# A change to a kernel

A Trainium2 kernel in raw Bass. Each change is traced through the code before it is run; then its result is given, and at the end why.

## The inputs

From the reference program:

~~~python
D_MODEL = 1024
BATCH = 1
SEQ = 256
DEPTH = 1
MEM_LEN = 256
DA_HEADS = 4
DA_HEAD_DIM = 64
DA_V_DIM = 2 * DA_HEAD_DIM
DA_QK_WIDTH = DA_HEADS * 2 * DA_HEAD_DIM
DA_WIDTH = DA_HEADS * DA_V_DIM
RW_HEADS = 4
RW_HEAD_DIM = 64
RW_WIDTH = RW_HEADS * RW_HEAD_DIM
RW_DECAY_LORA = 64
RW_AAA_LORA = 64
RW_GATE_LORA = 128
RW_COLS = 3 * RW_WIDTH + RW_DECAY_LORA + RW_AAA_LORA + RW_GATE_LORA
MEM_HEADS = 4
MEM_HEAD_DIM = 64
MEM_WIDTH = MEM_HEADS * MEM_HEAD_DIM
D_MIX = DA_WIDTH + RW_WIDTH + MEM_WIDTH
D_IN = 2 * DA_QK_WIDTH + DA_WIDTH + RW_COLS + MEM_WIDTH
Q_BLOCK = 128
N_GROUPS = 4
EXPERTS_PER_GROUP = 4
N_EXPERTS = N_GROUPS * EXPERTS_PER_GROUP
TOP_K_IN_GROUP = 2
D_EXPERT = 512
RMS_EPS = 1e-6
RW_GN_EPS = 64e-5
MASK_VALUE = -1e30
DEPTH_2 = 2
HEAD_DIM = 64
N_HEADS = D_MODEL // HEAD_DIM
A_HEADS = N_HEADS // 2
A_BRANCHES = ((128, 1), (512, 4), (2048, 16))
B_HEADS = N_HEADS - A_HEADS
B_Q_RANK = D_MODEL // 4
IDX_HEADS = 8
IDX_DIM = 32
TOPK_MAX = 256
def setup_inputs(seed=0):
    out = dict(first_inputs(seed))
    for name, value in second_inputs(seed + 1).items():
        if name != "x":
            out[name + "_2"] = value
    return out
def setup_inputs(seed=0):
    import zlib
    import numpy as np
    out = dict(_drawn_inputs(seed))
    spreads = {}
    factors = {'da_lambda_q2': 2.722,
     'da_lambda_k2': 22.514,
     'rw_w2': 22.561,
     'rw_k_k': 23.313,
     'rw_k_a': 3.92,
     'rw_gn_w': 18.435,
     'rw_gn_b': 29.231,
     'mem_norm': 7.357,
     'mem_q_norm': 7.652,
     'mem_k_norm': 8.0,
     'b_group_router': 15.965,
     'b_expert_router': 30.75,
     'final_g_2': 23.823,
     'hyb_cq_g_2': 49.007,
     'swa_sinks_2': 11.321,
     'da_q_norm': 8.0,
     'da_k_norm': 5.717,
     'da_lambda_q1': 46.376,
     'da_lambda_k1': 64.0,
     'da_subln': 6.274,
     'ffn_norm': 6.031,
     'norm_g_2': 2.695,
     'rel_bias_table_2': 3.867}
    for name, (base, spread) in spreads.items():
        noise = np.random.default_rng([zlib.crc32(name.encode()), seed]).standard_normal(out[name].shape)
        drawn = base * np.exp(spread * noise) if base else spread * noise
        out[name] = jnp.asarray(drawn.astype(out[name].dtype))
    for name, factor in factors.items():
        out[name] = (out[name] * factor).astype(out[name].dtype)
    return out
~~~

## The kernel

This version passes the check below. Parts that the changes do not touch are left out, as marked.

~~~python
from contextlib import ExitStack
import numpy as np
import concourse.bass as bass
from concourse import mybir
F32 = mybir.dt.float32
F32R = mybir.dt.float32r
I32 = mybir.dt.int32
ALU = mybir.AluOpType
ACT = mybir.ActivationFunctionType
AX = mybir.AxisListType
P = 128
S = 256
T = S // P
D = 1024
KD = D // P
HD = 64
SLOT_TILES = 3
SLOT = KD * SLOT_TILES * P
GU = 2 * KD * P
PIECES = {"a": (0, GU // 2), "b": (GU // 2, GU), "d": (GU, SLOT)}
BIG = 1e30
GONE = -3e38
D_FF, D_EXPERT, N_EXPERTS = 2816, 512, 16
FF_TILES = D_FF // P
EXPERT_TILES = D_EXPERT // P
MOE_TILES = N_EXPERTS * EXPERT_TILES
GROUPS = 4
GROUP_TILES = MOE_TILES // GROUPS
N_RW, N_QKV, N_MEM, N_OUT, N_HYB, N_SWA = 3, 5, 2, 3, 8, 4
# ... lines 30 to 42 left out
N_SLOTS = FFD0 + FF_TILES
PCOL = {}
# ... lines 45 to 48 left out
PCOLS = sum(n for _, n in PCOL.values())
PROW = {}
for _name, _n in (("gn_w", 256), ("gn_b", 256), ("final_g", 1024), ("b_router", 20), ("sinks", 16)):
    PROW[_name] = sum(n for _, n in PROW.values()), _n
PROWS = sum(n for _, n in PROW.values())
SMALLW = {}
for _name, _n in (("w2a2", 256), ("g2", 256), ("wq", 1536), ("router", 160)):
    SMALLW[_name] = sum(n for _, n in SMALLW.values()), _n
SMALLWS = sum(n for _, n in SMALLW.values())
LEVELS = (1, 2, 4, 8, 16, 32, 64)
CONSTS = {}
# ... lines 60 to 63 left out
CONSTW = sum(n for _, n in CONSTS.values())
DA_SLOPES = [2.0 ** (-8.0 * (h + 1) / 4) for h in range(4)]
KAPPA = float(np.exp(-0.5))
LAM_INIT = 0.8 - 0.6
RMS_EPS = 1e-6
TOP_ROUNDS = S // 4 // 8
RW_GN_EPS = 64e-5
def block_program(nc, wstream, x_in, mem_in, pos_in, pos_cols_in, pcol_in, prow_in, smallw_in, const_in, table_in, bias_lookup_in,
                  bias_dram, out):
    ctx = ExitStack()
    with ctx:
        def sb(name, shape, dt=F32):
            return ctx.enter_context(nc.sbuf_tensor(name, shape, dt))
        sems = {}
        def S_(name):
            if name not in sems:
                sems[name] = ctx.enter_context(nc.semaphore(name))
            return sems[name]
        raw = sb("raw", [P, 2, SLOT])
        w_hi = sb("w_hi", [P, 2, SLOT], F32R)
        w_lo = sb("w_lo", [P, 2, SLOT], F32R)
        xT_hi = sb("xT_hi", [P, KD, S], F32R)
        xT_lo = sb("xT_lo", [P, KD, S], F32R)
        h_hi = sb("h_hi", [P, 2, S], F32R)
# ... lines 88 to 98 left out
        ps = ctx.enter_context(nc.psum_tensor("ps", [P, 8, 512], F32))
        def at(kb, *shape):
            n = int(np.prod(shape))
            o = int(kb * 256)
            assert o + n <= arena_kb * 256
            v = arena[:, o:o + n]
            names = "abcd"[:len(shape)]
            if len(shape) > 1:
                v = v.rearrange(f"p ({' '.join(names)}) -> p {' '.join(names)}", **dict(zip(names[1:], shape[1:])))
            return v
        def part(table, of, name):
            o, n = table[name]
            return of[:, o:o + n]
        def pc(name):
            return part(PCOL, pcol, name)
        def pr(name):
            return part(PROW, prow, name)
        def cst(name):
            return part(CONSTS, const, name)
        def sw(name):
            return part(SMALLW, smallw, name)
        ident = cst("ident")
        taken = [0]
        def stats(n):
            o = taken[0]
            taken[0] += n
            assert taken[0] <= 256
            return stat[:, o:o + n]
# ... lines 127 to 156 left out
        RW_BASE = 32
# ... lines 158 to 189 left out
        rt_taken = [0]
        def rts(*shape):
            n = int(np.prod(shape))
            o = rt_taken[0]
            rt_taken[0] += n
            v = at(4, 1024)[:, o:o + n]
            return v if len(shape) == 1 else v.rearrange("p (a b) -> p a b", b=shape[1])
        rt_l, rt_em = rts(T, 20), rts(T, 16)
        rt_gm, rt_gx, rt_gs, rt_one = rts(T), rts(T, 4), rts(T), rts(T, 4)
# ... lines 199 to 216 left out
        def n_dest(view, c):
            return lambda t, w: view[:, t, c:c + w]
# ... lines 219 to 281 left out
        DA_UNITS = 8
        def g_of(i):
            return pc("norm_g")[:, 8 * i:8 * i + 8]
# ... lines 285 to 297 left out
        def plus(value, i, per):
            return value if i is None else i * per + value
        def ff_loop(eng, tile, tiles, unroll=None):
            unroll = unroll or (EXPERT_TILES if tiles == MOE_TILES else 2)
            tile(0)
            tile(1)
            with eng.Fori(0, (tiles - 4) // unroll) as i:
                for j in range(unroll):
                    tile(2 + j, i, unroll)
            tile(tiles - 2)
            tile(tiles - 1)
        def group_tiles(eng, tile, flush):
            for g in range(GROUPS):
                ff_loop(eng, lambda f, i=None, per=0: tile(g, f, i, per), GROUP_TILES, EXPERT_TILES)
                if g % 2:
                    flush(g)
# ... lines 314 to 316 left out
            def load(part_, slot, n, i=None):
                lo, hi = PIECES[part_]
                src = wstream[n, :, lo:hi] if i is None else wstream[bass.ds(2 * i + n, 1), :, lo:hi].rearrange(
                    "o p n -> (o p) n")
                if n >= 2:
                    sp.wait_ge(S_(f"hi_{part_}"), plus(n - 1, i, 2))
                    sp.wait_ge(S_(f"lo_{part_}"), plus(n - 1, i, 2))
                sp.dma_start(raw[:, slot, lo:hi], src).then_inc(S_(f"raw_{part_}{slot}"), 16)
# ... lines 325 to 343 left out
            def inverse_rms(i):
                pool.wait_ge(S_("ssq_ready"), i + 1)
                if i:
                    pool.wait_ge(S_("xs_ready"), i)
                    pool.wait_ge(S_("xs1_ready"), i)
                nc.gpsimd.tensor_scalar(meansq, ssq, RMS_EPS, None, ALU.add).then_inc(S_("meansq_ready"), 1)
                pool.wait_ge(S_("meansq_ready"), i + 1)
                nc.gpsimd.tensor_tensor(rstd, meansq, minus_half, ALU.pow).then_inc(S_("rstd_ready"), 1)
# ... lines 352 to 398 left out
        def _(act):
            step = [0]
            def link(ins):
                step[0] += 1
                ins.then_inc(S_("act_step"), 1)
                act.wait_ge(S_("act_step"), step[0])
            def split_hi(n, part_, i=None, per=0):
                slot = n % 2
                lo, hi = PIECES[part_]
                if n >= 2:
                    act.wait_ge(S_(f"{part_}_used"), plus(n - 1, i, per))
                act.wait_ge(S_(f"raw_{part_}{slot}"), plus(16 * (n // 2 + 1), i, 8 * per))
                nc.scalar.activation(w_hi[:, slot, lo:hi], raw[:, slot, lo:hi], ACT.Copy).then_inc(
                    S_(f"hi_{part_}"), 1)
# ... lines 413 to 432 left out
            def norm(c, wait=None):
                n = norms[c]
                if n["norm"]:
                    if c:
                        act.wait_ge(S_("xs_ready"), normed[c])
                    for t in range(T):
                        act.wait_ge(S_(wait[0]), wait[1] + t if wait[0] == "y_added" else wait[1])
                        ins = nc.scalar.activation(scaled[:, t, :], n["src"][:, t, :], ACT.Square,
                                                   scale=D ** -0.5, accum_out=ssq[:, t:t + 1])
                    ins.then_inc(S_("ssq_ready"), 1)
                    act.wait_ge(S_("rstd_ready"), normed[c] + 1)
                    nc.scalar.activation(scaled[:, 1, :], n["src"][:, 1, :], ACT.Copy, scale=rstd[:, 1:2]).then_inc(
                        S_("xs1_ready"), 1)
                for q in range(4):
                    act.wait_ge(S_("tr_ready"), 4 * c + q + 1)
                    for k in (2 * q, 2 * q + 1):
                        ins = nc.scalar.activation(xT_hi[:, k, :], ps[:, 4 + q, S * (k % 2):S * (k % 2) + S],
                                                   ACT.Copy, scale=n["gain"][:, k:k + 1])
                    ins.then_inc(S_("xt_hi"), 1)
            def exp_unit(u):
                un = units[u]
                w = un["nk"] * P
                act.wait_ge(S_("att_max"), u + 1)
                for m in range(2):
                    ins = nc.scalar.activation(se[:, u % 4, m, 0:w], se[:, u % 4, m, 0:w], ACT.Exp,
                                               bias=nmax[:, u % 4, m:m + 1], accum_out=den[:, u % 8, m:m + 1])
                if un["kind"] == "c":
                    ins = nc.scalar.activation(esink[:, u % 8], nsink[:, u % 4], ACT.Exp)
                ins.then_inc(S_("att_exp"), 1)
            def evac_unit(u):
                un = units[u]
                nb = un["nk"] * (1 if un["kind"] == "da" else 2)
                act.wait_ge(S_("att_tr"), u + 1)
                if u >= 2:
                    act.wait_ge(S_("att_pv"), u - 1)
                nc.scalar.activation(pt[:, u % 2, 0:nb].rearrange("p b t -> p (b t)"), ps[:, 4 + u % 2, 0:nb * P],
                                     ACT.Copy).then_inc(S_("att_pt"), 1)
            def attention(u0, u1):
                for i in range(u0, u1 + 3):
                    if i < u1:
                        exp_unit(i)
                    if u0 <= i - 2 < u1:
                        evac_unit(i - 2)
            def feed_forward(n0, tiles, f0):
                def tile(f, i=None, per=0):
                    n = n0 + f
                    if n + 1 < N_SLOTS:
                        split_hi(n + 1, "a", i, per)
                        split_hi(n + 1, "b", i, per)
                    act.wait_ge(S_("b_used"), plus(n + 1, i, per))
                    if f0 + f >= 2:
                        act.wait_ge(S_("h_ready"), plus(f0 + f - 1, i, per))
                    nc.scalar.activation(silu[:, f % 2, :], ps[:, 4 + f % 2, 0:S], ACT.Silu).then_inc(
                        S_("silu_ready"), 1)
                    if n + 1 < N_SLOTS:
                        split_hi(n + 1, "d", i, per)
                ff_loop(act, tile, tiles)
            def gather(pair):
                for q in range(4):
                    act.wait_ge(S_("pick_psum"), 4 * pair + q + 1)
                    for k in (2 * q, 2 * q + 1):
                        ins = nc.scalar.activation(xT_hi[:, k, :], ps[:, 4 + q, S * (k % 2):S * (k % 2) + S],
                                                   ACT.Copy, scale=norms[3]["gain"][:, k:k + 1])
                    ins.then_inc(S_("pick_hi"), 1)
            def experts_by_group():
# ... lines 498 to 502 left out
                def h_hi_part(F, i=None, per=0):
                    b = F % 2
                    act.wait_ge(S_("ht_psum"), plus(F + 1, i, per))
                    if F >= 2:
                        act.wait_ge(S_("d_used"), plus(MOE0 + F - 1, i, per))
                    nc.scalar.activation(h_hi[:, b, 0:P], ps[:, 6 + b, 0:P], ACT.Copy).then_inc(S_("ht_hi"), 1)
                def evac(g):
                    act.wait_ge(S_("d_used"), MOE0 + GROUP_TILES * (g + 1))
                    nc.scalar.activation(y_grp[:, g, :], ps[:, 2 * (g % 2):2 * (g % 2) + 2, :].rearrange(
                        "p b s -> p (b s)"), ACT.Copy).then_inc(S_("y_grp_ready"), 1)
                def tile(g, f, i, per):
                    F = GROUP_TILES * g + f
# ... lines 515 to 527 left out
                def flush(g):
                    h_hi_part(GROUP_TILES * (g + 1) - 1)
                    evac(g)
                    if g == 1:
                        gather(1)
# ... lines 533 to 682 left out
        def _(dve):
            step = [0]
            tt, ts, stt = nc.vector.tensor_tensor, nc.vector.tensor_scalar, nc.vector.scalar_tensor_tensor
            def link(ins):
                step[0] += 1
                ins.then_inc(S_("dve_step"), 1)
                dve.wait_ge(S_("dve_step"), step[0])
            def split_lo(n, part_, i=None, per=0):
                slot = n % 2
                lo, hi = PIECES[part_]
                dve.wait_ge(S_(f"hi_{part_}"), plus(n + 1, i, per))
                tt(w_lo[:, slot, lo:hi], raw[:, slot, lo:hi], w_hi[:, slot, lo:hi].bitcast(F32), ALU.subtract
                   ).then_inc(S_(f"lo_{part_}"), 1)
            def proj(n, residual=False):
                if n + 1 < N_SLOTS:
                    for part_ in PIECES:
                        split_lo(n + 1, part_)
                if residual:
                    dve.wait_ge(S_("d_used"), n + 1)
                    pair, n_first, places = psum_places(n)
                    w = len(places) * P
                    c = places[0][1][2]
                    for t in range(T):
                        ins = tt(x_res[:, t, c:c + w], ps[:, pair + t, 0:w], x_res[:, t, c:c + w], ALU.add)
                    ins.then_inc(S_("evacuated"), 1)
            def norm(c):
                n = norms[c]
                if n["norm"]:
                    dve.wait_ge(S_("rstd_ready"), normed[c] + 1)
                    ts(scaled[:, 0, :], n["src"][:, 0, :], rstd[:, 0:1], None, ALU.mult).then_inc(S_("xs_ready"), 1)
                for q in range(4):
                    dve.wait_ge(S_("xt_hi"), 4 * c + q + 1)
                    for k in (2 * q, 2 * q + 1):
                        ins = stt(xT_lo[:, k, :], ps[:, 4 + q, S * (k % 2):S * (k % 2) + S], n["gain"][:, k:k + 1],
                                  xT_hi[:, k, :].bitcast(F32), ALU.mult, ALU.subtract)
                    ins.then_inc(S_("xt_lo"), 1)
            def max_unit(u):
# ... lines 720 to 742 left out
            def combine_unit(u):
                w, r = units[u]["nk"] * P, u % 4
                dve.wait_ge(S_("att_exp"), u + 1)
                link(nc.vector.reciprocal(rden[:, u % 2], den[:, u % 8]))
                link(tt(nlam1, rden[:, u % 2, 1:2], nlam, ALU.mult))
                link(ts(se[:, r, 0, 0:w], se[:, r, 0, 0:w], rden[:, u % 2, 0:1], None, ALU.mult))
                stt(se[:, r, 0, 0:w], se[:, r, 1, 0:w], nlam1, se[:, r, 0, 0:w], ALU.mult, ALU.add).then_inc(
                    S_("att_comb"), 1)
# ... lines 751 to 764 left out
            def attention(u0, u1, rounds=()):
                for i in range(u0, u1 + 4):
                    if i < u1:
                        max_unit(i)
                    if u0 <= i - 1 < u1 and units[i - 1]["kind"] == "da":
                        combine_unit(i - 1)
                    for r in rounds[2 * (i - u0):2 * (i - u0) + 2] if i < u1 else rounds[2 * (u1 - u0):]:
                        top_round(*r)
                    if i >= u1:
                        rounds = ()
                    if u0 <= i - 4 < u1:
                        out_unit(i - 4)
            def top_round(t, r):
                w = P * (t + 1)
                s_ = sc[:, t, 0:w]
                src = s_ if r == 0 else scw[:, 0:w]
                link(nc.vector.max(m8, src))
                link(nc.vector.match_replace(scw[:, 0:w], m8, src, GONE))
                if r == TOP_ROUNDS - 1:
                    link(tt(smask[:, t, 0:w], scw[:, 0:w], s_, ALU.is_equal))
                    ts(smask[:, t, 0:w], smask[:, t, 0:w], -BIG, None, ALU.mult).then_inc(S_("key_mask"), 1)
# ... lines 786 to 815 left out
            def gather(pair):
                for q in range(4):
                    dve.wait_ge(S_("pick_hi"), 4 * pair + q + 1)
                    for k in (2 * q, 2 * q + 1):
                        ins = stt(xT_lo[:, k, :], ps[:, 4 + q, S * (k % 2):S * (k % 2) + S],
                                  norms[3]["gain"][:, k:k + 1], xT_hi[:, k, :].bitcast(F32), ALU.mult, ALU.subtract)
                    ins.then_inc(S_("pick_lo"), 1)
            def experts_by_group():
# ... lines 824 to 830 left out
                def h_lo_part(F, i=None, per=0):
                    b = F % 2
                    dve.wait_ge(S_("ht_hi"), plus(F + 1, i, per))
                    tt(h_lo[:, b, 0:P], ps[:, 6 + b, 0:P], h_hi[:, b, 0:P].bitcast(F32), ALU.subtract).then_inc(
                        S_("h_ready"), 1)
                def tile(g, f, i, per):
                    F = GROUP_TILES * g + f
# ... lines 838 to 854 left out
                def flush(g):
                    h_lo_part(GROUP_TILES * (g + 1) - 1)
                    if g == 1:
                        gather(1)
# ... lines 859 to 938 left out
                    def masked(dst, bank, a, mask):
                        src = ps[:, bank, :].rearrange("p (j a t) -> p j a t", j=2, a=2)[:, :, a, :]
                        return tt(dst[:, u, :], src, cst(mask).unsqueeze(1).broadcast_to([P, 2, P]), ALU.mult)
# ... lines 942 to 965 left out
            for c in range(T):
                dve.wait_ge(S_("rw_rhs"), c + 1)
                for i in range(2):
                    ins = nc.vector.tensor_copy(rhs_sb[:, i:4:2, :], ps[:, i, 0:2 * HD].rearrange("p (j e) -> p j e", j=2))
                ins.then_inc(S_("rhs_ready"), 1)
                dve.wait_ge(S_("rw_u"), c + 1)
                ts(u_sb, ps[:, 2, 0:4 * HD].rearrange("p (h e) -> p h e", h=4), -1.0, None, ALU.mult).then_inc(
                    S_("u_ready"), 1)
                if c == 0:
                    dve.wait_ge(S_("rw_state"), 1)
                    for j in range(2):
                        for i in range(2):
                            o = slice(HD * i, HD * i + HD)
                            ins = ts(s0[o, j, :], ps[o, 3, HD * (2 * j + i):HD * (2 * j + i) + HD], fac[o, j:j + 1], None,
                                     ALU.mult)
                    ins.then_inc(S_("s0_ready"), 1)
                dve.wait_ge(S_("rw_out"), c + 1)
                for i in range(2):
                    ins = nc.vector.tensor_copy(y_sb[:, c, i:4:2, :], ps[:, 4 + i, 0:2 * HD].rearrange("p (j e) -> p j e", j=2))
                ins.then_inc(S_("rw_y_out"), 1)
            dve.wait_ge(S_("rw_y_out"), T)
            ys = y_sb.rearrange("p t h e -> p (t h) e")
            y2 = y_sq.rearrange("p t h e -> p (t h) e")
            m_, v2_ = rw_st[:, 0:8], rw_st2[:, 0:8]
            link(nc.vector.tensor_reduce(m_, ys, AX.X, ALU.add))
            link(ts(m_, m_, 1.0 / HD, None, ALU.mult))
            link(tt(ys, ys, m_.unsqueeze(2).broadcast_to([P, 8, HD]), ALU.subtract))
            link(tt(y2, ys, ys, ALU.mult))
            nc.vector.tensor_reduce(v2_, y2, AX.X, ALU.add).then_inc(S_("rw_var"), 1)
            dve.wait_ge(S_("rw_gnstd"), 1)
            link(nc.vector.reciprocal(rw_st2[:, 8:16], rw_st[:, 8:16]))
            link(tt(ys, ys, rw_st2[:, 8:16].unsqueeze(2).broadcast_to([P, 8, HD]), ALU.mult))
            yt = y_sb.rearrange("p t h e -> p t (h e)")
            dve.wait_ge(S_("prow_loaded"), 16)
            link(tt(yt, yt, pr("gn_w").unsqueeze(1).broadcast_to([P, T, S]), ALU.mult))
            tt(y2, v_tok.rearrange("p t (h e) -> p (t h) e", h=4),
               rk_sum.rearrange("p t h -> p (t h)").unsqueeze(2).broadcast_to([P, 8, HD]), ALU.mult)
            link(tt(yt, yt, pr("gn_b").unsqueeze(1).broadcast_to([P, T, S]), ALU.add))
            link(tt(ys, ys, y2, ALU.add))
            dve.wait_ge(S_("vec_stored"), 32)
            tt(mixed[:, :, 512:768], yt, g_tok, ALU.mult).then_inc(S_("rw_y"), 1)
            for n in range(QKV0, MEM0):
                proj(n)
            norm(1)
            for n in range(MEM0, OUT0):
                proj(n)
            dve.wait_ge(S_("pos_loaded"), 32)
            for t in range(T):
                nc.vector.tensor_copy(dist[:, t, :], posi[:, 0:S])
            link(nc.vector.tensor_copy(posc, posi[:, S:S + T]))
            for t in range(T):
                stt(dist[:, t, :], dist[:, t, :], posc[:, t:t + 1], cst("causal")[:, S * t:S * t + S], ALU.subtract,
                    ALU.add)
            dve.wait_ge(S_("evacuated"), evac_until(OUT0 - 1))
            qk2 = qk.rearrange("p a t c -> p (a t c)")
            sq2 = sq_buf.rearrange("p a t c -> p (a t c)")
            link(tt(sq2, qk2, qk2, ALU.mult))
            link(nc.vector.tensor_reduce(hss[:, 0:32], sq2.rearrange("p (g e) -> p g e", e=HD), AX.X, ALU.add))
            mk = mkv[:, :, 0:S]
            tt(sq_buf[:, 0, :, 0:S], qm, qm, ALU.mult)
            link(tt(sq_buf[:, 1, :, 0:S], mk, mk, ALU.mult))
            for a in range(2):
                ins = nc.vector.tensor_reduce(hss[:, 32 + 8 * a:40 + 8 * a].rearrange("p (t g) -> p t g", t=T),
                                              sq_buf[:, a, :, 0:S].rearrange("p t (g e) -> p t g e", e=HD), AX.X, ALU.add)
            ins.then_inc(S_("head_ss"), 1)
            dve.wait_ge(S_("head_std"), 1)
            link(nc.vector.reciprocal(hrs, hss))
            qkg = qk2.rearrange("p (g e) -> p g e", e=HD)
            tt(qkg, qkg, hrs[:, 0:32].unsqueeze(2).broadcast_to([P, 32, HD]), ALU.mult).then_inc(S_("qk_scaled"), 1)
            for v, o in ((qm, 32), (mk, 40)):
                for t in range(T):
                    vg = v[:, t, :].rearrange("p (g e) -> p g e", e=HD)
                    ins = tt(vg, vg, hrs[:, o + 4 * t:o + 4 * t + 4].unsqueeze(2).broadcast_to([P, 4, HD]), ALU.mult)
            ins.then_inc(S_("qk_scaled"), 1)
            attention(*ATT1)
            dve.wait_ge(S_("att_out"), ATT1[1])
            o_da = mixed[:, :, 0:512]
            link(tt(sq_buf[:, 0], o_da, o_da, ALU.mult))
            nc.vector.tensor_reduce(hss[:, 0:8], sq_buf[:, 0].rearrange("p t (g e) -> p (t g) e", e=P), AX.X, ALU.add
                                    ).then_inc(S_("head_ss"), 1)
            dve.wait_ge(S_("head_std"), 2)
            link(nc.vector.reciprocal(hrs[:, 0:8], hss[:, 0:8]))
            for t in range(T):
                vg = mixed[:, t, 0:512].rearrange("p (g e) -> p g e", e=P)
                ins = tt(vg, vg, hrs[:, 4 * t:4 * t + 4].unsqueeze(2).broadcast_to([P, 4, P]), ALU.mult)
            ins.then_inc(S_("mixed_ready"), 1)
            norm(2)
            for n in range(OUT0, MOE0):
                proj(n, residual=True)
            norm(3)
            dve.wait_ge(S_("logits_psum"), 1)
            nc.vector.tensor_copy(rt_lt[0:20, :], ps[0:20, 3, 0:S]).then_inc(S_("logits"), 1)
            dve.wait_ge(S_("route_psum"), 1)
            for t in range(T):
                ins = tt(rt_l[:, t, :], ps[:, t, 0:20], pr("b_router"), ALU.add)
            link(ins)
            grp, exps = rt_l[:, :, 0:4], rt_l[:, :, 4:20]
            def wide(v, n):
                return v.unsqueeze(2).broadcast_to([P, T, n])
            desc4, desc16 = (cst(f"desc{n}").rearrange("p (t n) -> p t n", t=T) for n in (4, 16))
            link(nc.vector.tensor_reduce(rt_gm, grp, AX.X, ALU.max))
            tt(rt_gx, grp, wide(rt_gm, 4), ALU.subtract)
            link(tt(rt_one, grp, wide(rt_gm, 4), ALU.is_equal))
            link(tt(rt_one, rt_one, desc4, ALU.mult))
            link(nc.vector.tensor_reduce(rt_rank, rt_one, AX.X, ALU.max))
            link(tt(rt_one, rt_one, wide(rt_rank, 4), ALU.is_equal))
            link(ts(rt_mask, rt_one, 1.0, BIG, ALU.subtract, ALU.mult))
            for t in range(T):
                ins = tt(rt_em[:, t, :].rearrange("p (g e) -> p g e", g=4), exps[:, t, :].rearrange("p (g e) -> p g e", g=4),
                         rt_mask[:, t, :].unsqueeze(2).broadcast_to([P, 4, 4]), ALU.add)
            link(ins)
            for m, hot in ((rt_m1, rt_h1), (rt_m2, rt_h2)):
                link(nc.vector.tensor_reduce(m, rt_em, AX.X, ALU.max))
                link(tt(hot, rt_em, wide(m, 16), ALU.is_equal))
                link(tt(hot, hot, desc16, ALU.mult))
                link(nc.vector.tensor_reduce(rt_rank, hot, AX.X, ALU.max))
                link(tt(hot, hot, wide(rt_rank, 16), ALU.is_equal))
                link(stt(rt_em, hot, -3 * BIG, rt_em, ALU.mult, ALU.add))
            tt(rt_d21, rt_m2, rt_m1, ALU.subtract).then_inc(S_("route_top"), 1)
            dve.wait_ge(S_("cum_psum"), 1)
            link(nc.vector.tensor_copy(rt_cum.rearrange("p a b -> p (a b)"), ps[:, 2, 0:12]))
            link(nc.vector.tensor_reduce(rt_crowd, rt_cum[:, 2, :], AX.X, ALU.max))
            nc.vector.tensor_copy(crowd[:, :], rt_crowd).then_inc(S_("crowd_ready"), 1)
            dve.wait_ge(S_("route_exp"), 1)
            link(nc.vector.tensor_reduce(rt_gs, rt_gx, AX.X, ALU.add))
            link(nc.vector.reciprocal(rt_ps, rt_gs))
            link(ts(rt_w1, rt_e21, 1.0, None, ALU.add))
            link(nc.vector.reciprocal(rt_w1, rt_w1))
            link(tt(rt_w1, rt_w1, rt_ps, ALU.mult))
            link(tt(rt_w2, rt_w1, rt_e21, ALU.mult))
            tt(rt_h1, rt_h1, wide(rt_w1, 16), ALU.mult)
            link(tt(rt_h2, rt_h2, wide(rt_w2, 16), ALU.mult))
            tt(rt_gate, rt_h1, rt_h2, ALU.add).then_inc(S_("gates"), 1)
            dve.wait_ge(S_("crowd_ready"), 1)
            fullest = dve.value_load(crowd[0:1, 0:1], min_val=0, max_val=S)
            with dve.If(fullest <= P):
                experts_by_group()
            with dve.Else():
                dve.wait_ge(S_("gate_ready"), 8)
                feed_forward(*ffs[0], 0)
            norm(4)
            feed_forward(*ffs[1], 1)
            norm(5)
            for n in range(HYB0, HOUT0):
                proj(n)
            dve.wait_ge(S_("evacuated"), evac_until(HOUT0 - 1))
            link(tt(cqsq, cq, cq, ALU.mult))
            nc.vector.tensor_reduce(hss[:, 0:2], cqsq, AX.X, ALU.add).then_inc(S_("cq_ss"), 1)
            dve.wait_ge(S_("head_std"), 3)
            link(nc.vector.reciprocal(hrs[:, 0:2], hss[:, 0:2]))
            for t in range(T):
                ins = ts(cq[:, t, :], cq[:, t, :], hrs[:, t:t + 1], None, ALU.mult)
            ins.then_inc(S_("cq_scaled"), 1)
            link(ts(widx, widx, 2.0 ** -4, None, ALU.mult))
            for t in range(T):
                w = P * (t + 1)
                s_ = sc[:, t, 0:w]
                dve.wait_ge(S_("relu_ready"), t + 1)
                link(ts(s_, relu[:, 0, 0, 0:w], widx[:, t, 0:1], None, ALU.mult))
                for h in range(1, 8):
                    ins = stt(s_, relu[:, h % 4, h // 4, 0:w], widx[:, t, h:h + 1], s_, ALU.mult, ALU.add)
                    if h < 7:
                        link(ins)
                ins.then_inc(S_("idx_sum"), 1)
                dve.wait_ge(S_("idx_sum"), t + 1)
                link(tt(s_, s_, cst("causal")[:, S * t:S * t + w], ALU.add))
            dve.wait_ge(S_("bias_loaded"), 16)
            attention(*ATT2, rounds=[(t, r) for t in range(T) for r in range(TOP_ROUNDS)])
            attention(*ATT3)
            norm(6)
            for n in range(HOUT0, FFB0):
                proj(n, residual=True)
            norm(7)
            feed_forward(*ffs[2], 2)
            norm(8)
            feed_forward(*ffs[3], 3)
            norm(9)
            for n in range(SWA0, SOUT0):
                proj(n)
            dve.wait_ge(S_("bias_loaded"), 32)
            attention(*ATT4)
            norm(10)
            for n in range(SOUT0, FFD0):
                proj(n, residual=True)
            norm(11)
            feed_forward(*ffs[4], 4)
            dve.wait_ge(S_("rstd_ready"), sum(n["norm"] for n in norms) + 1)
            for t in range(T):
                stt(scaled[:, t, :], x_res[:, t, :], rstd[:, t:t + 1], pr("final_g"), ALU.mult, ALU.mult).then_inc(
                    S_("final"), 1)
        @block.tensor
        def _(pe):
            mm = nc.tensor.matmul
            def mm3(out_, stat_, mov, start, stop):
                a = mm(out_, stat_[0], mov[0], start=start, stop=False)
                b = mm(out_, stat_[0], mov[1], start=False, stop=False)
                c = mm(out_, stat_[1], mov[0], start=False, stop=stop)
                return a, b, c
            def flip(out_, in_):
                return nc.tensor.transpose(out_, in_, ident)
            def norm(c, wait=None):
                n = norms[c]
                if n["norm"]:
                    pe.wait_ge(S_("xs_ready"), normed[c] + 1)
                    pe.wait_ge(S_("xs1_ready"), normed[c] + 1)
                if wait:
                    pe.wait_ge(S_(wait[0]), wait[1])
                src = scaled if n["norm"] else n["src"]
                for q in range(4):
                    for k in (2 * q, 2 * q + 1):
                        for t in range(T):
                            o = S * (k % 2) + P * t
                            ins = flip(ps[:, 4 + q, o:o + P], src[:, t, P * k:P * k + P])
                    ins.then_inc(S_("tr_ready"), 1)
            def transposed(c, k):
                if c is not None and k % 2 == 0:
                    pe.wait_ge(S_("xt_lo"), 4 * c + k // 2 + 1)
            def proj(n, c=None):
                for s in ("hi_a", "lo_a", "hi_b", "lo_b", "hi_d", "lo_d"):
                    pe.wait_ge(S_(s), n + 1)
                q = proj_index[n]
                if q >= 2:
                    pe.wait_ge(S_("evacuated"), q - 1)
                pair, n_first, places = psum_places(n)
                s = n % 2
                wv = [w[:, s, :].rearrange("p (k c) -> p k c", k=KD) for w in (w_hi, w_lo)]
                jobs = []
                if n_first:
                    c0, w = n_first[0] * P, len(n_first) * P
                    for t in range(T):
                        jobs.append([(ps[:, pair + t, 0:w], [x[:, k, P * t:P * t + P] for x in (xT_hi, xT_lo)],
                                      [v[:, k, c0:c0 + w] for v in wv]) for k in range(KD)])
                for j, it, views in places:
                    if it[0] == "T":
                        jobs.append([(views[0], [v[:, k, P * j:P * j + P] for v in wv],
                                      [x[:, k, :] for x in (xT_hi, xT_lo)]) for k in range(KD)])
                for i, job in enumerate(jobs):
                    for k, (o, st, mv) in enumerate(job):
                        transposed(None if i else c, k)
                        last = mm3(o, st, mv, k == 0, k == KD - 1)
                last[0].then_inc(S_("a_used"), 1)
                last[1].then_inc(S_("b_used"), 1)
                last[2].then_inc(S_("d_used"), 1)
            def scores_unit(u):
                un = units[u]
                w, t = un["nk"] * P, un["t"]
                if u >= 2:
                    pe.wait_ge(S_("att_max"), u - 1)
                for m in range(2):
                    o = slice(HD * m, HD * m + HD)
                    ins = mm(ps[:, 2 * (u % 2) + m, 0:w], un["q"][o, P * t:P * t + P], un["k"][o, 0:w], start=True,
                             stop=True)
                ins.then_inc(S_("att_scores"), 1)
            def trans_unit(u):
                un = units[u]
                da = un["kind"] == "da"
                pe.wait_ge(S_("att_comb" if da else "att_exp"), u + 1)
                if u >= 2:
                    pe.wait_ge(S_("att_pt"), u - 1)
                for m in range(1 if da else 2):
                    for kb in range(un["nk"]):
                        b = m * un["nk"] + kb
                        ins = flip(ps[:, 4 + u % 2, P * b:P * b + P], se[:, u % 4, m, P * kb:P * kb + P])
                ins.then_inc(S_("att_tr"), 1)
            def pv_unit(u):
                un = units[u]
                da, nk = un["kind"] == "da", un["nk"]
                pe.wait_ge(S_("att_pt"), u + 1)
                if u >= 2:
                    pe.wait_ge(S_("att_out"), u - 1)
                for m in range(1 if da else 2):
                    for kb in range(nk):
                        if da:
                            o, v = ps[:, 6 + u % 2, 0:P], v_da[:, kb, P * un["h"]:P * un["h"] + P]
                        else:
                            o, v = ps[:, 6 + u % 2, HD * m:HD * m + HD], un["v"](m, kb)
                        ins = mm(o, pt[:, u % 2, m * nk + kb, :], v, start=kb == 0, stop=kb == nk - 1)
                ins.then_inc(S_("att_pv"), 1)
            def attention(u0, u1):
                for i in range(u0, u1 + 3):
                    if i < u1:
                        scores_unit(i)
                    if u0 <= i - 2 < u1:
                        trans_unit(i - 2)
                    if u0 <= i - 3 < u1:
                        pv_unit(i - 3)
            def feed_forward(n0, tiles, f0, call):
                def down(f, i=None, per=0):
                    n, b = n0 + f, f % 2
                    s = n % 2
                    pe.wait_ge(S_("h_ready"), plus(f0 + f + 1, i, per))
                    pe.wait_ge(S_("hi_d"), plus(n + 1, i, per))
                    pe.wait_ge(S_("lo_d"), plus(n + 1, i, per))
                    for t in range(T):
                        for half in range(2):
                            c = GU + 512 * half
                            *_, last = mm3(ps[:, 2 * t + half, :], [h[:, b, P * t:P * t + P] for h in (h_hi, h_lo)],
                                          [w[:, s, c:c + 512] for w in (w_hi, w_lo)], f == 0, f == tiles - 1)
                        if f == tiles - 1 and t == 0:
                            last.then_inc(S_("y_tile"), 1)
                    last.then_inc(S_("d_used"), 1)
                def tile(f, i=None, per=0):
                    n, b = n0 + f, f % 2
                    s = n % 2
                    by_k = n0 == MOE0
                    if f >= 2:
                        pe.wait_ge(S_("h_ready"), plus(f0 + f - 1, i, per))
                    for g in range(2):
                        if not g or not by_k:
                            for part_ in "ab" if by_k else "ab"[g]:
                                pe.wait_ge(S_(f"hi_{part_}"), plus(n + 1, i, per))
                                pe.wait_ge(S_(f"lo_{part_}"), plus(n + 1, i, per))
                        for k in range(KD):
                            transposed(None if f or g else call, k)
                            c = (2 * k + g if by_k else g * KD + k) * P
                            last = mm3(ps[:, 4 + b, S * g:S * g + S], [w[:, s, c:c + P] for w in (w_hi, w_lo)],
                                       [x[:, k, :] for x in (xT_hi, xT_lo)], k == 0, k == KD - 1)
                        if not by_k:
                            last[2].then_inc(S_(("a_used", "b_used")[g]), 1)
                    if by_k:
                        last[1].then_inc(S_("a_used"), 1)
                        last[2].then_inc(S_("b_used"), 1)
                    if f:
                        down(f - 1, i, per)
                ff_loop(pe, tile, tiles)
                down(tiles - 1)
            def gather(pair):
                for q in range(4):
                    for k in (2 * q, 2 * q + 1):
                        for t in range(T):
                            ins = mm(ps[:, 4 + q, S * (k % 2):S * (k % 2) + S], scaled[:, t, P * k:P * k + P],
                                     sel[:, t, S * pair:S * pair + S], start=t == 0, stop=t == T - 1)
                    ins.then_inc(S_("pick_psum"), 1)
            def experts_by_group():
                pe.wait_ge(S_("sel_ready"), 1)
                gather(0)
                for g in range(GROUPS):
                    for t in range(T):
                        flip(ps[:, g // 2, S * (g % 2) + P * t:S * (g % 2) + P * t + P], sel[:, t, P * g:P * g + P])
                pe.wait_ge(S_("gates"), 1)
                for g in range(GROUPS):
                    for t in range(T):
                        ins = mm(ps[:, 2, 4 * g:4 * g + 4], sel[:, t, P * g:P * g + P], rt_gate[:, t, 4 * g:4 * g + 4],
                                 start=t == 0, stop=t == T - 1)
                ins.then_inc(S_("sel_t_psum"), 1)
                def turn(F, i=None, per=0):
                    pe.wait_ge(S_("h_full"), plus(F + 1, i, per))
                    flip(ps[:, 6 + F % 2, 0:P], h32[:, F % 2, 0:P]).then_inc(S_("ht_psum"), 1)
                def down(F, first, last_, i=None, per=0):
                    n, b, g = MOE0 + F, F % 2, F // GROUP_TILES
                    pe.wait_ge(S_("h_ready"), plus(F + 1, i, per))
                    pe.wait_ge(S_("hi_d"), plus(n + 1, i, per))
                    pe.wait_ge(S_("lo_d"), plus(n + 1, i, per))
                    if first and g == 0:
                        pe.wait_ge(S_("places_ready"), 1)
                    elif first and g >= 2:
                        pe.wait_ge(S_("y_grp_ready"), g - 1)
                    for half in range(2):
                        c = GU + 512 * half
                        *_, ins = mm3(ps[:, 2 * (g % 2) + half, :], [h[:, b, 0:P] for h in (h_hi, h_lo)],
                                     [w[:, n % 2, c:c + 512] for w in (w_hi, w_lo)], first, last_)
                    ins.then_inc(S_("d_used"), 1)
                def tile(g, f, i, per):
                    F = GROUP_TILES * g + f
                    n, b = MOE0 + F, F % 2
                    s = n % 2
                    wv = [w[:, s, 0:GU].rearrange("p (k c) -> p k c", k=KD) for w in (w_hi, w_lo)]
                    if F >= 2:
                        pe.wait_ge(S_("h_full"), plus(F - 1, i, per))
                    for k in range(KD):
                        if f == 0 and g % 2 == 0 and k % 2 == 0:
                            pe.wait_ge(S_("pick_lo"), 4 * (g // 2) + k // 2 + 1)
                        if k % (KD // 2) == 0:
                            part_ = "b" if k else "a"
                            if k and (g % 2 or f):
                                turn(F - 1, i, per)
                            pe.wait_ge(S_(f"hi_{part_}"), plus(n + 1, i, per))
                            pe.wait_ge(S_(f"lo_{part_}"), plus(n + 1, i, per))
                        *_, ins = mm3(ps[:, 4 + b, 0:2 * P],
                                      [x[:, k, P * (g % 2):P * (g % 2) + P] for x in (xT_hi, xT_lo)],
                                      [v[:, k] for v in wv], k == 0, k == KD - 1)
                        if k == KD // 2 - 1:
                            ins.then_inc(S_("a_used"), 1)
                    ins.then_inc(S_("b_used"), 1)
                    if g % 2 or f:
                        down(F - 1, i is None and f == 1, f == 0, i, per)
                def flush(g):
                    F = GROUP_TILES * (g + 1) - 1
                    turn(F)
                    down(F, False, True)
                    if g == 1:
                        gather(1)
                group_tiles(pe, tile, flush)
                pe.wait_ge(S_("y_grp_ready"), GROUPS)
                for t in range(T):
                    for half in range(2):
                        for g in range(GROUPS):
                            ins = mm(ps[:, 2 * t + half, :], sel_t[:, g, P * t:P * t + P],
                                     y_grp[:, g, 512 * half:512 * half + 512], start=g == 0, stop=g == GROUPS - 1)
                    ins.then_inc(S_("scattered" if t else "y_tile"), 1)
            pe.wait_ge(S_("ident_loaded"), 16)
            norm(0)
            pe.wait_ge(S_("const_loaded"), 16)
            pe.wait_ge(S_("setup_done"), 1)
            mm(ps[:, 0, 0:2], cst("ones"), lamp, start=True, stop=True).then_inc(S_("lam_sum"), 1)
            pe.wait_ge(S_("tab_loaded"), 32)
            for v in range(2):
                ins = mm(ps[0:16, 1 + v, :], tab[0:34, :], oh[0:34, v, :], start=True, stop=True)
            ins.then_inc(S_("vec_psum"), 1)
            for n in range(RW0, QKV0):
                proj(n, 0 if n == RW0 else None)
            pe.wait_ge(S_("smallw_loaded"), 16)
            pe.wait_ge(S_("rw_act_in"), 1)
            pe.wait_ge(S_("vec_ready"), 1)
            for j in range(2):
                mm(ps[:, 0, S * j:S * j + S], sw("w2a2")[0:64, P * j:P * j + P], rw_tanh[0:64, :], start=True, stop=True)
            for j in range(2):
                mm(ps[:, 1, S * j:S * j + S], sw("w2a2")[64:128, P * j:P * j + P], rw_x[64:128, 6, :], start=True, stop=True)
            for t in range(T):
                ins = mm(ps[:, 2, S * t:S * t + S], rw_sg[:, P * t:P * t + P], sw("g2"), start=True, stop=True)
            ins.then_inc(S_("rw_lora"), 1)
            pe.wait_ge(S_("rw_kksq"), 1)
            for j in range(2):
                ins = mm(ps[:, 3, S * j:S * j + S], cst("blockones"), two["sq"][:, j, :], start=True, stop=True)
            ins.then_inc(S_("rw_kksum"), 1)
            pe.wait_ge(S_("elem_done"), 1)
            pe.wait_ge(S_("evacuated"), evac_until(QKV0 - 1))
            for j in range(2):
                for t in range(T):
                    flip(ps[:, 4, S * t + P * j:S * t + P * j + P], rw_x[:, 4 + j, P * t:P * t + P])
            for j in range(2):
                flip(ps[:, 5, P * j:P * j + P], rw_b[:, j, 0:P])
                flip(ps[:, 5, S + P * j:S + P * j + P], rw_k[:, j, 0:P])
            for t in range(T):
                for j in range(2):
                    ins = mm(ps[:, 6, 4 * t:4 * t + 4], rw_rk[:, j, P * t:P * t + P],
                             cst("headsel")[:, 4 * j:4 * j + 4], start=j == 0, stop=j == 1)
            ins.then_inc(S_("rw_tok"), 1)
            pe.wait_ge(S_("tok_ready"), 1)
            pe.wait_ge(S_("g_ready"), 1)
            for c in range(T):
                if c:
                    pe.wait_ge(S_("gram_masked"), c)
                    pe.wait_ge(S_("l1t_ready"), c)
                w = slice(P * c, P * c + P)
                for j in range(2):
                    for i in range(2):
                        o = slice(HD * i, HD * i + HD)
                        ar = rw_ar[o, j, c].rearrange("p a t -> p (a t)")
                        mm(ps[:, i, S * j:S * j + S], rw_b[o, j, w], ar, start=True, stop=True)
                        mm(ps[:, 2 + i, S * j:S * j + S], rw_k[o, j, w], ar, start=True, stop=True)
                        ins = mm(ps[:, 4 + i, P * j:P * j + P], rw_ar[o, j, c, 0, :], rw_b[o, j, w], start=True, stop=True)
                ins.then_inc(S_("rw_gram"), 1)
            pe.wait_ge(S_("gram_masked"), T)
            for i in range(len(LEVELS) - 1):
                pe.wait_ge(S_("lev_ready"), i + 1)
                for g in range(T):
                    pe.wait_ge(S_("inv_ready"), 2 * i + g + 1)
                    for u in range(4):
                        ins = mm(ps[:, g, P * u:P * u + P], levt[i % 2][:, 4 * g + u, :], inv[:, 4 * g + u, :],
                                 start=True, stop=True)
                    ins.then_inc(S_("inv_prod"), 1)
                for g in range(T):
                    pe.wait_ge(S_("prod_ready"), 2 * i + g + 1)
                    for u in range(4 * g, 4 * g + 4):
                        c = slice(P * (u % 4), P * (u % 4) + P)
                        if i < len(LEVELS) - 2:
                            mm(ps[:, 2 + g, c], invt[:, u, :], prod[:, u, :], start=True, stop=True)
                        ins = mm(ps[:, 4 + g, c], prod[:, u, :], invt[:, u, :], start=True, stop=True)
                    ins.then_inc(S_("inv_mm"), 1)
            pe.wait_ge(S_("inv_ready"), 2 * len(LEVELS))
            for c in range(T):
                if c:
                    pe.wait_ge(S_("s0_ready"), 1)
                for h in range(4):
                    j, i = h // 2, h % 2
                    o = slice(HD * i, HD * i + HD)
                    r = ps[:, i, HD * j:HD * j + HD]
                    if c:
                        mm(r, rw_ar[o, j, c, 0, :], s0[o, j, :], start=True, stop=False)
                    ins = mm(r, l2t[:, 4 * c + h, :], v_tok[:, c, HD * h:HD * h + HD], start=c == 0, stop=True)
                ins.then_inc(S_("rw_rhs"), 1)
                pe.wait_ge(S_("rhs_ready"), c + 1)
# ... lines 1449 to 1500 left out
            for k in range(KD):
                for x in (xT_hi, xT_lo):
                    ins = mm(ps[0:20, 3, 0:S], rw[:, k, :], x[:, k, :].bitcast(F32), start=k == 0 and x is xT_hi,
                             stop=k == KD - 1 and x is xT_lo)
            ins.then_inc(S_("logits_psum"), 1)
# ... lines 1506 to 1579 left out
def _tiles(w, n):
    return [w[:, P * j:P * j + P].reshape(KD, P, P).transpose(1, 0, 2) for j in range(n)]
def _projection_slots(out, at, tiles):
    for i, tile in enumerate(tiles):
        view = out[at + i // SLOT_TILES].reshape(P, KD, SLOT_TILES * P)
        view[:, :, P * (i % SLOT_TILES):P * (i % SLOT_TILES) + P] = tile
def _ff_slots(out, at, gate, up, down, by_k=False):
    n = gate.shape[1] // P
    v = out[at:at + n]
    for g, w in enumerate((gate, up)):
        pair = v[:, :, 0:GU].reshape(n, P, KD, 2, P)[:, :, :, g] if by_k else v[:, :, 0:GU].reshape(n, P, 2, KD, P)[:, :, g]
        pair[...] = w.reshape(KD, P, n, P).transpose(2, 1, 0, 3)
    v[:, :, GU:] = down.reshape(n, P, D)
def _columns(a, n):
    return a.reshape(n, P).T
def _bucket(d):
    d = np.maximum(d, 0)
    large = 16 + (np.log(np.maximum(d, 1).astype(np.float32) / np.float32(16)) / np.float32(np.log(128.0))
                  * np.float32(16)).astype(np.int32)
    return np.where(d < 16, d, np.minimum(large, 31))
def _constants():
    c = np.zeros((P, CONSTW), np.float32)
    def put(name, v):
        o, n = CONSTS[name]
        c[:, o:o + n] = v
# ... lines 1605 to 1608 left out
    def level(m, row, col):
        return (row // (2 * m) == col // (2 * m)) & (row % (2 * m) >= m) & (col % (2 * m) < m)
# ... lines 1611 to 1617 left out
    put("desc16", np.tile(np.arange(16, 0, -1), T)[None, :])
    put("iota", np.arange(P)[None, :])
    put("desc4", np.tile(np.arange(4, 0, -1), T)[None, :])
    return c
def _bias_lookup():
    d = 255 - np.arange(512)
    v = np.zeros((34, 2, 512), np.float32)
    v[_bucket(d), :, np.arange(512)] = 1.0
    count = ((d <= 128).astype(int) + (d % 4 == 0) + (d % 16 == 0)) * (d >= 0)
    v[32, 0] = np.where(count > 0, np.log(np.maximum(count, 1)), -BIG)
    v[33, 0] = np.where(d >= 0, 0.0, -BIG)
    v[32:34, 1] = np.where((d >= 0) & (d < P), 0.0, -BIG)
    return v
def kernel(**inputs):
# ... lines 1632 to 1659 left out
    def put(name, v):
        at, n = PCOL[name]
        pcol[:v.shape[0], at:at + n] = v
    for name in ("attn_norm", "mem_norm", "ffn_norm"):
        put(name, _columns(a[name], 8))
# ... lines 1665 to 1688 left out
    for name, v in arrays.items():
        v = _np.ascontiguousarray(v)
        feed[f"in_{name}"] = v
        args.append(nc.dram_tensor(f"in_{name}", v.shape, _mybir.dt.from_np(v.dtype), kind="ExternalInput").ap())
    args.append(nc.dram_tensor("bias_tiles", (2, 16, P, 3 * P), F32, kind="Internal").ap())
    args.append(nc.dram_tensor("out", (S, D), F32, kind="ExternalOutput").ap())
# ... lines 1695 to 1698 left out
~~~

## The check

Each version is built for the chip and then run in the instruction-level simulator with its race detector on. The run must end, and the outputs must be finite and agree with the reference within bounds. A version can fail by a data race, a semaphore race, a deadlock, NaN or inf, wrong values, a read of memory that it has not written, or a refusal by the build. The simulator fills memory that was never written with NaN and refuses most reads of bytes that still belong to an earlier tile.

## Change 1, to the kernel above

~~~diff
--- before.py
+++ after.py
@@ -1163,6 +1163,10 @@
                 return a, b, c
             def flip(out_, in_):
                 return nc.tensor.transpose(out_, in_, ident)
+            steady = xT_hi.rearrange("p k s -> p (k s)")
+            def keep_busy(out_, n):
+                for _ in range(n):
+                    mm(out_, xT_hi[:, 0, 0:P], steady[:, 0:out_.shape[1]], start=True, stop=True)
             def norm(c, wait=None):
                 n = norms[c]
                 if n["norm"]:
@@ -1211,6 +1215,7 @@
                 w, t = un["nk"] * P, un["t"]
                 if u >= 2:
                     pe.wait_ge(S_("att_max"), u - 1)
+                keep_busy(ps[:, 2 * (u % 2), :], 2)
                 for m in range(2):
                     o = slice(HD * m, HD * m + HD)
                     ins = mm(ps[:, 2 * (u % 2) + m, 0:w], un["q"][o, P * t:P * t + P], un["k"][o, 0:w], start=True,
~~~

### Trace

1. Hunk one adds `steady`, a flat [128, 2048] view of `xT_hi` (F32R), and `keep_busy(out_, n)`. The helper issues n matmuls with stationary `xT_hi[:, 0, 0:P]`, moving `steady[:, 0:out_.shape[1]]`, `start=True, stop=True` and no increment. Hunk two calls it in `scores_unit(u)` after the `att_max` wait: `keep_busy(ps[:, 2 * (u % 2), :], 2)`. It touches PSUM bank 0 (u even) or 2 (u odd). No semaphore, pool or allocation changes.

2. Are the operands legal? `ps` is [P, 8, 512], so `ps[:, 2 * (u % 2), :]` is [128, 512] and `out_.shape[1]` is 512. One output is 512 fp32, 2048 bytes, exactly one bank. Stationary is 128 by 128; moving is 128 by 512, within TensorE's limit. Both are F32R slices of one SBUF tensor, the dtype `mm3` already uses with the same buffer. The rearrange merges adjacent dimensions (k stride 256, s stride 1), so the partition stays dim 0. Legal.

3. Who wrote the bytes? `steady[:, 0:512]` is `xT_hi` for k = 0 and 1. ACT's `norm(c)` writes every `xT_hi[:, k, :]` for k = 0..7, with `xt_hi` after each pair. DVE waits `xt_hi` before `xt_lo`, and PE's `transposed(c, k)` waits `xt_lo` at 4c + 1 before its first projection use. These waits put the k = 0, 1 write before the projections, and attention comes after them. Some calls for later c lie in left-out lines, but those projections need the same data. The bytes are initialized and finite.

4. Can ACT overwrite `xT_hi` while a filler reads it? After ATT1 the next printed writer is ACT `norm(2)`, which first waits `act.wait_ge(S_("tr_ready"), 4 * c + q + 1)`, i.e. 9 for q = 0. PE raises that on a flip in its own `norm(2)`, behind all of ATT1. The Trainium skill's TensorE page says MATMULs start and complete in program order, so count 9 implies the fillers have finished reading. The same holds after ATT2/ATT3 with `norm(6)` (25), and after ATT4 with `norm(10)` (41). The expert `gather` writes fall between `norm(3)` and `norm(4)`, outside attention. Closed by the `tr_ready` wait.

5. Does the wider write hit scores still being read? u = 0: bank 0, no `att_max` wait. u = 1: bank 2, also none. u = 2: bank 0 again, after `att_max` >= 1, unit 0's count. Middle u = 5: bank 2 after `att_max` >= 4, i.e. units 0..3, unit 3 being the last user of banks 2 and 3. Last of ATT1, u = 7: bank 2 after 6, so unit 5 is finished. Unit u-1 may still be read, but in the other pair. The body of `max_unit` is left out; its count already has to release the same bank for the m = 0 score write.

6. What about an earlier phase's reader in columns 256..511, which the old scores never wrote? The m = 0 score matmul wrote this same bank at this same place in the queue. PSUM collisions go by bank and quadrant, even for disjoint columns, so the bank had to be free of other engines then too. The releases before ATT1 and before the later attentions are partly in left-out lines. Data parked in columns 256..511 across attention cannot be excluded from those lines, but no printed line reads such data: projection outputs are consumed through `evacuated`, and setup products at banks 0 to 2 precede `vec_ready`.

7. Does the filler corrupt scores? For m = 0 both fillers write `xT` products to bank 0 or 2, then the score matmul writes 0:w with `start=True`. It clears the bank's bits and overwrites the data in 0:w. PSUM writes land in issue order. m = 1 uses bank 1 or 3, untouched. No accumulation is open here: transposes use banks 4/5 and value products banks 6/7. Leftover columns w..511 are not score columns.

8. Row groups: the filler uses all 128 rows and the m = 0 score rows 0..63. The shared rows make these overlapping uses of the array, and program-order completion covers their order. The m = 1 score uses rows 64..127 in another bank.

9. Could a wait be met wrongly, or a cycle form? The filler waits for nothing and increments nothing. `att_scores` remains on the final real score matmul, so every count stays the same.

10. The riskiest access is the full-bank write at u = 0, preceded by left-out lines. The following real score needs the same bank, and its `start=True` overwrites the filler in the score columns. For SBUF, the `tr_ready` wait closes reuse. No fault was found; the forecast is a pass with only extra PE work.

Verdict before the run: it passes the check (chance of passing: 90 in 100).

### Result

The version passed the check. It also gave the right result on a Trainium2 chip.

## Why change 1 passed

A near version failed with a data race:

~~~text
PsumBankConflict: PSUM bank conflict (core 0): DVE READ(ps) and the earlier PE WRITE(ps) both use PSUM bank 6, partitions 0-31, and nothing orders them: the earlier instruction is PE instruction #839 and engine DVE is only synchronized with PE instructions through #837.
Prior Instruction I-5825 :  PE Matmult out=[dt.float32@ps_set+3200:[[4096, 128], [1, 384]]] in=[dt.float32r@xT_hi_set:[[2048, 128], [1, 384]], dt.float32r@xT_hi_set:[[2048, 128], [1, 128]]] start_tensor_calc=True stop_tensor_calc=True tile_size=(128, 128) tile_position=(0, 0) 
[cut]
~~~

From that version to this one:

~~~diff
--- before.py
+++ after.py
@@ -1216,4 +1216,5 @@
                 if u >= 2:
                     pe.wait_ge(S_("att_max"), u - 1)
+                keep_busy(ps[:, 2 * (u % 2), :], 2)
                 for m in range(2):
                     o = slice(HD * m, HD * m + HD)
@@ -1250,5 +1251,4 @@
                     if i < u1:
                         scores_unit(i)
-                    keep_busy(ps[:, 6 + i % 2, P:512], 2)
                     if u0 <= i - 2 < u1:
                         trans_unit(i - 2)
~~~

The easiest place to break is the bank that the filler writes. `keep_busy(ps[:, 2 * (u % 2), :], 2)` takes all of bank 0 or 2 while DVE may still be busy with earlier scores. From u = 2 on it stands behind `pe.wait_ge(S_("att_max"), u - 1)`, and for every u the m = 0 score matmul writes the same bank next on the same queue, so it needs no release that the score does not need. That matmul's `start=True` overwrites columns 0:w. The `xT_hi` operand is kept from being rewritten early by ACT's `tr_ready` wait.

The near version put `keep_busy(ps[:, 6 + i % 2, P:512], 2)` in `attention`, with no wait on `att_out`. In trip i it took the bank of `pv_unit(i - 4)`, issued one trip before, whose result DVE likely was still to read. The guard `pe.wait_ge(S_("att_out"), u - 1)` comes only later, inside `pv_unit`, and for unit i-3 asks for i-4, which covers units through i-5. The message shows the output 3200 elements in: 6 * 512 + 128, so bank 6 from column 128, 384 wide. Other columns do not help: the PSUM page says collisions go by bank and quadrant, and the message names bank 6, partitions 0-31. The DVE instruction is not named; `out_unit` is likely.

The trace in hindsight. The forecast was right. Step 5 decided it, with step 6's point that the real score matmul uses the same bank at the same place in the queue. Step 5's "Last of ATT1, u = 7" is a guess: the bounds of ATT1 are in left-out lines; the wait formula holds for any u. Recounted: u = 5 waits for 4, u = 7 for 6, and `tr_ready` asks 9, 25 and 41 for norms 2, 6 and 10. Step 5 also rested on the unseen body of `max_unit`, and step 6 on unseen releases before the attentions and on possible data in columns 256..511. The checked run and the right result on the chip settle those doubts for this version.

To carry over. When filler matmuls are added to a pipelined PE queue, check that a wait already passed at that point releases the whole PSUM bank they write, since using columns the reader leaves alone does not avoid a conflict.
